# A change to a kernel

A Trainium2 kernel in raw Bass. Each change is traced through the code before it is run; then its result is given, and at the end why.

## The inputs

From the reference program:

~~~python
D_MODEL = 1024
BATCH = 1
SEQ = 256
DEPTH = 1
A_HEADS = 8
A_HEAD_DIM = 64
A_WIDTH = A_HEADS * A_HEAD_DIM
MOBA_BLOCK = 256
MOBA_TOPK = 3
MOBA_Q_CHUNK = 32
B_HEADS = 8
B_NOPE = 64
B_ROPE = 32
B_V = 64
B_WIDTH = B_HEADS * B_V
Q_LORA = 256
KV_LORA = 128
MLA_Q_BLOCK = 128
PEER_HEADS = 8
PEER_NKEYS = 128
PEER_EXPERTS = PEER_NKEYS * PEER_NKEYS
PEER_HALF = 128
PEER_QDIM = 2 * PEER_HALF
PEER_TOPK = 16
PEER_TOKEN_CHUNK = 128
ROPE_THETA = 10000.0
RMS_EPS = 1e-6
IN_WIDTHS = (A_WIDTH, A_WIDTH, A_WIDTH, Q_LORA, KV_LORA, B_ROPE, D_MODEL, D_MODEL)
IN_TOTAL = 3 * A_WIDTH + Q_LORA + KV_LORA + B_ROPE + 2 * D_MODEL
DEPTH_2 = 2
PLE_DIM = 256
N_EVEN = (DEPTH_2 + 1) // 2
N_ODD = DEPTH_2 // 2
A_WIDTH_2 = D_MODEL // 2
A_GROUPS = 4
A_GROUP_DIM = A_WIDTH_2 // A_GROUPS
A_CHUNK = 128
B_HEADS_2 = 4
B_HEAD_DIM = (D_MODEL // 2) // B_HEADS_2
B_WIDTH_2 = B_HEADS_2 * B_HEAD_DIM
B_CONV = 4
B_CHUNK = 64
C_HEADS = 8
C_HEAD_DIM = D_MODEL // (2 * C_HEADS)
Q_BLOCK = 128
def setup_inputs(seed=0):
    out = dict(first_inputs(seed))
    for name, value in second_inputs(seed + 1).items():
        if name != "x":
            out[name + "_2"] = value
    return out
def setup_inputs(seed=0):
    import zlib
    import numpy as np
    out = dict(_drawn_inputs(seed))
    spreads = {}
    factors = {'mix_norm_g': 7.725,
     'q_norm_g': 8.0,
     'kv_norm_g': 8.0,
     'ffn_norm_g': 26.08,
     'gmlp_v_gain_2': 3.643,
     'gdn_a_log_2': 3.092,
     'attn_q_gain_2': 2.991,
     'attn_k_gain_2': 3.301,
     'diff_lambda_2': 5.582,
     'ln_ple_2': 5.002}
    for name, (base, spread) in spreads.items():
        noise = np.random.default_rng([zlib.crc32(name.encode()), seed]).standard_normal(out[name].shape)
        drawn = base * np.exp(spread * noise) if base else spread * noise
        out[name] = __import__('jax').numpy.asarray(drawn.astype(out[name].dtype))
    for name, factor in factors.items():
        out[name] = (out[name] * factor).astype(out[name].dtype)
    return out
~~~

## The kernel

This version passes the check below. Parts that the changes do not touch are left out, as marked.

~~~python
from contextlib import ExitStack
import math
import numpy as np
import concourse.bass as bass
from concourse import mybir
F32 = mybir.dt.float32
F32R = mybir.dt.float32r
BF16 = mybir.dt.bfloat16
U32 = mybir.dt.uint32
I32 = mybir.dt.int32
ACT = mybir.ActivationFunctionType
ALU = mybir.AluOpType
AX_X = mybir.AxisListType.X
P = 128
SEQ, D = 256, 1024
NT = SEQ // P
KD = D // P
# ... lines 18 to 20 left out
A_H, A_DH = 8, 64
B_H, B_NOPE, B_ROPE, B_V = 8, 64, 32, 64
B_DK = B_NOPE + B_ROPE
Q_LORA, KV_LORA = 256, 128
VC_W = 512 + Q_LORA + KV_LORA + B_ROPE
PE_H, NKEYS, TOPK = 8, 128, 16
G_H, G_DK, G_CH = 4, 128, 64
M_G = 4
# ... lines 29 to 34 left out
RING = 4
# ... lines 36 to 39 left out
R_START, R_QUERY, R_LAST, R_EVEN, R_MLP, R_PLE, R_ODD = 0, 1, 2, 3, (4, 7), (5, 8), 6
# ... lines 41 to 54 left out
R_ALL = R_DT + 4
N_FREQ = A_DH // 2 + B_ROPE // 2
ROWS_OVER = -(-R_ALL // SEQ)
def chunk_plan():
    plan, first = [], {}
    def rows(name, src, blocks, c0, width):
        first[name] = len(plan)
        plan.extend((src, "row", k, c0, width) for k in blocks)
    def cols(name, src, blocks):
        first[name] = len(plan)
        plan.extend((src, "col", n, 0, D) for n in blocks)
# ... lines 66 to 74 stand in the diff
    cols("query", "w_query", range(16))
    cols("u", "expert_u", range(NKEYS))
    rows("v", "expert_v", range(NKEYS), 0, D)
# ... lines 78 to 81 left out
    for layer in range(2):
# ... lines 83 to 87 left out
        for f in range(D_FF // P + 1):
            if f < D_FF // P:
                plan.append((f"w_mlp1_{layer}", "col", f, 0, D))
            if f:
                plan.append((f"w_mlp2_{layer}", "row", f - 1, 0, D))
        rows(f"ple{layer}", f"w_ple_{layer}", range(PLE // P), 0, D)
# ... lines 94 to 100 stand in the diff
QUAD = 4
STEPS = SEQ // QUAD
LOOPED = HALF - 4
# ... lines 104 to 126 left out
def share(semaphore, signals):
    base, shared = 0, {}
    for name, count in signals:
        shared[name] = (semaphore, base)
# ... lines 131 to 154 stand in the diff
                          ("o1", 2)]),
    **share("small_pool", [("l2_r", 1), ("v_mean", 1), ("vb", 1), ("v_r", 1), ("gv", 1), ("kd", 1),
                           ("dec_q", 1), ("zg", 1), ("o_r", 2),
# ... lines 158 to 160 left out
def program(nc, ins, out):
    ctx = ExitStack()
    with ctx:
        base = -(-nc.sbuf_base // 32) * 32
# ... lines 165 to 167 left out
        def sem(name):
            name = SHARED.get(name, (name, 0))[0]
            if name not in sems:
                sems[name] = ctx.enter_context(nc.semaphore(name))
            return sems[name]
        def upto(name, value):
            return value + SHARED.get(name, (name, 0))[1]
        KB = 1024
        BIG, HT, MISC = 48 * KB, 176 * KB, 192 * KB
        w_raw = at("w_raw", 0, [P, RING, 1024])
        w_hi = at("w_hi", 16 * KB, [P, RING, 1024], F32R)
        w_lo = at("w_lo", 32 * KB, [P, RING, 1024], F32R)
        hT_hi = at("hT_hi", HT, [P, KD, SEQ], F32R)
        hT_lo = at("hT_lo", HT + 8 * KB, [P, KD, SEQ], F32R)
# ... lines 182 to 187 left out
        ident = small("ident", [P, P])
# ... lines 189 to 212 left out
        rstd = small("rstd", [P, 2])
# ... lines 214 to 221 left out
        stat = small("stat", [P, 64])
# ... lines 223 to 232 left out
        def big(name, kb, shape, dtype=F32):
            assert kb * KB + 4 * int(np.prod(shape[1:])) <= 128 * KB, name
            return at(name, BIG + int(kb * KB), shape, dtype)
# ... lines 236 to 238 left out
        QK = big("QK", 0, [P, NT, 16, 64])
        VC = big("VC", 8, [P, NT, VC_W])
        GA = big("GA", 16, [P, NT, D])
# ... lines 242 to 247 stand in the diff
        QTB = big("QTB", 64, [P, 2 * B_H, SEQ])
        Sm = big("Sm", 80, [P, 2, 3 * P])
        Pr = big("Pr", 83, [P, 2, 3 * P])
        PT = big("PT", 86, [P, 2, 3 * P])
        Y = big("Y", 90, [P, 2, NT, 8, 64])
        rope_t = big("rope_t", 114, [P, NT, 16, 32])
        rope_u = big("rope_u", 109, [P, NT, 16, 32])
        ang = big("ang", 118, [P, NT, 2, N_FREQ])
        ang_k = big("ang_k", 118.75, [P, NT, 2, N_FREQ])
        CN = big("CN", 106, [P, NT, 384])
        mx = big("mx", 119.5, [P, 16, 2])
        sums = big("sums", 119.625, [P, 16, 2])
        M = big("M", 0, [P, NT, D])
        M2 = big("M2", 32, [P, NT, D])
        cT_hi = big("cT_hi", 40, [P, 3, SEQ], F32R)
        cT_lo = big("cT_lo", 43, [P, 3, SEQ], F32R)
        act_e = big("act_e", 0, [P, NKEYS, SEQ])
        QPT = big("QPT", 64, [P, 16, SEQ])
        KST = big("KST", 80, [P, 16, NKEYS])
        SC = big("SC", 88, [P, NT, 16, NKEYS])
        tk_s2 = big("tk_s2", 104, [P, 256])
        tk_v = big("tk_v", 105, [P, NT, 16, TOPK])
# ... lines 270 to 281 left out
        rows = big("rows", 0, [P, R_ALL])
# ... lines 283 to 346 left out
        acc = [ctx.enter_context(nc.psum_tensor(f"acc{i}", [P, 512], F32)) for i in range(4)]
        col = [ctx.enter_context(nc.psum_tensor(f"col{i}", [P, 512], F32)) for i in range(2)]
        mb = [ctx.enter_context(nc.psum_tensor(f"mb{i}", [P, 512], F32)) for i in range(2)]
# ... lines 350 to 359 left out
        def have_rstd(eng, which, t=NT - 1):
            eng.wait_ge(sem("rstd"), NT * which + t + 1)
# ... lines 362 to 368 left out
        sp_a, sp_e, sp_u, sp_l, sp_low, sp_sum = (mb[1][:, 8 * i:8 * i + 8] for i in range(6))
        block = ctx.enter_context(nc.Block())
        def src_of(j):
# ... lines 372 to 377 stand in the diff
            if width == VC_W:
                return [(0, 512), (512, VC_W)]
            if width == 520:
# ... lines 381 to 390 left out
        def acc_full(eng, g, bank):
            if bank < 3:
                eng.wait_ge(sem("acc_full"), 3 * GROUPS.index(g) + bank + 1)
            else:
                used(eng, last_of[g])
        def used(eng, j, i=0):
            eng.wait_ge(sem(f"used{j % RING}"), upto(f"used{j % RING}", j // RING + i + 1))
        @block.sync
        def _(sp):
            sp.dma_start(X[:, 0, :], x_dram[:, 0, :]).then_inc(sem("x0_in"), 16)
            sp.dma_start(cols[:, :], ins["cols"]).then_inc(sem("cols_in"), 16)
            def load(j, src=None, i=0):
                s = j % RING
                use = j // RING + i
                if j >= RING:
# ... lines 406 to 413 stand in the diff
                    sp.dma_start(pos_i[:, :], ins["positions"]).then_inc(sem("pos_in"), 16)
                    sp.dma_start(rows_f[:, :], ins["freqs"].to_broadcast([P, N_FREQ])).then_inc(
                        sem("freq_in"), 16)
                if j == FIRST["query"] + 8:
                    sp.wait_ge(sem("ev_wout"), upto("ev_wout", 4))
                    sp.dma_start(x_spill, X[:, :, :]).then_inc(sem("x_spilled"), 16)
                    sp.dma_start(KST[:, :, :], ins["sub_keys"]).then_inc(sem("keys_in"), 16)
                if j == FIRST["zba"]:
                    used(sp, V0 + 1)
                    sp.wait_ge(sem("x_spilled"), 16)
                    sp.dma_start(XB[:, :, :], x_spill).then_inc(sem("x_back"), 16)
                    sp.wait_ge(sem("gate"), STEPS)
                    sp.dma_start(WST[:, :, :], ins["gmlp_w"]).then_inc(sem("wst_in"), 16)
                    sp.wait_ge(sem("W_lo"), ROWS_OVER)
                    sp.dma_start(rows[:, :], ins["rows"].to_broadcast([P, R_ALL])).then_inc(
                        sem("rows_in"), 16)
                if j in LOOPS:
                    with sp.Fori(0, LOOPS[j]) as i:
                        for q in range(4):
                            name, kind, b = PLAN[j + q][:3]
                            n = i * (PLAN[j + 4 + q][2] - b) + b
                            src = ins[name][n] if kind == "col" else ins[name][bass.ds(n * P, P), :]
# ... lines 436 to 440 left out
            for b in range(4):
                t, c = b // 2, slice((b % 2) * 512, (b % 2 + 1) * 512)
                sp.wait_ge(sem("x_ple1"), upto("x_ple1", b + 1))
                sp.dma_start(out_dram[:, t, c], X[:, t, c]).then_inc(sem("stored"), 16)
            sp.wait_ge(sem("stored"), 64)
            sp.wait_ge(sem("x_spilled"), 16)
        @block.tensor
        def _(pe):
            mm = nc.tensor.matmul
# ... lines 450 to 461 stand in the diff
                            pe.wait_ge(sem(freed), upto(freed, 2 * t + n + 1))
                        mm(o, hi(t), w_hi[:, s, a:b], start=first, stop=False)
                        mm(o, hi(t), w_lo[:, s, a:b], start=False, stop=False)
                        m = mm(o, lo(t), w_hi[:, s, a:b], start=False, stop=last)
                        if last and 2 * t + n < 3:
                            m.then_inc(sem("acc_full"), 1)
                m.then_inc(sem(f"used{s}"), 1)
            def row_group(g, freed, hi=None, lo=None, blocks=None, norm=None, before=None,
                          stream=None):
                j0 = FIRST[g]
                hi = hi or (lambda k: lambda t: hT_hi[:, k, t * P:(t + 1) * P])
                lo = lo or (lambda k: lambda t: hT_lo[:, k, t * P:(t + 1) * P])
                count = last_of[g] - j0 + 1
                for k in range(count):
                    b = k if blocks is None else blocks[k]
                    if norm is not None:
# ... lines 478 to 485 stand in the diff
                chunk_in(j, i)
                wh = w_hi[:, s, :].rearrange("p (k n) -> p k n", k=KD)
# ... lines 488 to 495 left out
                m.then_inc(sem(f"used{s}"), 1)
# ... lines 497 to 511 left out
            def block_in(norm, k):
                pe.wait_ge(sem("hT"), KD * norm + k + 1)
            def fills(name, banks, n0=0):
                for b, parts in enumerate(banks):
                    if b + n0 >= 2:
                        pe.wait_ge(sem(name + "_E"), upto(name + "_E", b + n0 - 1))
                    for c, src in parts:
                        rows_, n = src.shape[1], src.shape[0]
                        m = pe.transpose(mb[b % 2][0:rows_, c:c + n], src, ident[:, :])
                    m.then_inc(sem(name + "_T"), 1)
            pe.wait_ge(sem("ident"), 2)
            for b in range(4):
                for t in range(NT):
                    if b == 0:
                        pe.wait_ge(sem("x1_in" if t else "x0_in"), 16)
# ... lines 527 to 559 stand in the diff
                    return QTA[r, u // 2, :], QTA[r, 4 + u // 2, :]
                return QTB[0:B_DK, u - A_H, :], QTB[0:B_DK, u, :]
# ... lines 562 to 567 stand in the diff
                    sem("scores"), 1)
            def causal_fills(u, probs, done, freed):
                if u >= 2:
                    pe.wait_ge(sem(freed), upto(freed, u - 1))
# ... lines 572 to 574 left out
                m.then_inc(sem(done), 1)
            def values(u, pt, v, o, done):
                mm(o(0), pt[:, 0:P], v(0), start=True, stop=True)
                mm(o(1), pt[:, P:2 * P], v(0), start=True, stop=False)
                mm(o(1), pt[:, 2 * P:3 * P], v(1), start=False, stop=True).then_inc(sem(done), 1)
# ... lines 580 to 608 stand in the diff
                         for kk in range(2) for t in range(NT)] for b in range(4)])
            row_group("wout", "ev_br_b", stream="m")
            raw_T(T_QUERY, "ev_wout")
            for n in range(16):
# ... lines 613 to 619 left out
                col_chunk(FIRST["query"] + n, 0, n % 2, norm=T_QUERY if n == 0 else None,
                          hi=hq_hi, lo=hq_lo)
# ... lines 622 to 646 left out
            def v_round(r, first=False, last=False):
                for q in range(4):
                    n = r * 4 + q
                    hi, lo = (W0_hi, W0_lo) if first and q < 2 else (W_hi, W_lo)
                    pe.wait_ge(sem("W_hi"), n + 1)
                    pe.wait_ge(sem("W_lo"), n + 1)
                    row_chunk(V0 + q, r, lambda t: hi[:, q, t * P:(t + 1) * P],
                              lambda t: lo[:, q, t * P:(t + 1) * P],
                              first and q == 0, last and q == 3,
                              second_half=(lambda: pe.wait_ge(sem("u_gated"), STEPS))
# ... lines 657 to 672 left out
            pe.wait_ge(sem("pk_E"), upto("pk_E", 2))
# ... lines 674 to 725 left out
            pe.wait_ge(sem("fT_A"), upto("fT_A", 4))
# ... lines 727 to 857 left out
                pe.wait_ge(sem("aT_E"), upto("aT_E", h + 1))
# ... lines 859 to 881 left out
        def _(act):
            f = nc.scalar.activation
            counts = {}
            def then(ins, name):
                counts[name] = counts.get(name, 0) + 1
                ins.then_inc(sem(name), 1)
                act.wait_ge(sem(name), upto(name, counts[name]))
# ... lines 889 to 896 left out
            def split_to(j):
                while done[0] < min(j, len(PLAN)):
                    split(done[0])
                    done[0] += 1
# ... lines 901 to 912 left out
                      ACT.Copy, scale=gain_of(turn, k)).then_inc(sem("hT_hi"), 1)
                    if first and k == 1:
                        first()
            def evacuate(g, dst, func, ev, which):
                have_rstd(act, which)
                for t in range(NT):
                    for n in range(2):
                        acc_full(act, g, 2 * t + n)
                        o = dst(t, n)
                        f(o, acc[2 * t + n][:, 0:o.shape[1]], func,
                          scale=rstd[:, t:t + 1]).then_inc(sem(ev), 1)
            halves = lambda m: lambda t, n: m[:, t, n * 512:(n + 1) * 512]
            def stream_hi(name, fills=range(4)):
                for b in fills:
                    act.wait_ge(sem(name + "_T"), upto(name + "_T", b + 1))
                    f(hT_hi[:, 2 * b:2 * b + 2, :].rearrange("p k s -> p (k s)"), mb[b % 2][:, :],
                      ACT.Copy).then_inc(sem(name + "_H"), 1)
# ... lines 930 to 941 left out
            act.wait_ge(sem("angles"), upto("angles", 1))
            f(ang[:, :, :, :], ang[:, :, :, :], ACT.Sin).then_inc(sem("trig"), 1)
            split_to(FIRST["ga"] + 4)
            act.wait_ge(sem("ev_vc"), upto("ev_vc", 4))
            for t in range(NT):
                then(f(junk[:, 0, 0:Q_LORA], VC[:, t, 512:512 + Q_LORA], ACT.Square,
                       accum_out=stat[:, t:t + 1]), "css")
                then(f(junk[:, 0, 0:KV_LORA], VC[:, t, 768:768 + KV_LORA], ACT.Square,
                       accum_out=stat[:, 2 + t:3 + t]), "css")
            f(stat[:, 4:6], stat[:, 0:2], ACT.Sqrt, bias=epsc[:, 0:1], scale=1.0 / Q_LORA).then_inc(
# ... lines 952 to 975 stand in the diff
                if u >= 2:
                    act.wait_ge(sem("pT"), upto("pT", u - 1))
                f(Pr[:, u % 2, 0:P], Sm[:, u % 2, 0:P], ACT.Exp, bias=mx[:, u, 0:1], scale=scale,
                  accum_out=sums[:, u, 0:1]).then_inc(sem("exp0"), 1)
                f(Pr[:, u % 2, P:3 * P], Sm[:, u % 2, P:3 * P], ACT.Exp, bias=mx[:, u, 1:2],
# ... lines 981 to 989 stand in the diff
            row_squares("ev_wout", (0,))
            turned(T_QUERY, hq_hi)
            row_squares("ev_wout", (1,))
            have_rstd(act, R_QUERY)
            f(XN[:, 1, :], X[:, 1, :], ACT.Copy, scale=rstd[:, 1:2]).then_inc(sem("xn1"), 1)
            for n in range(16):
# ... lines 996 to 999 left out
                f(QPT[:, n, :], col[n % 2][:, 0:SEQ], ACT.Copy).then_inc(sem("qp"), 1)
            for b in range(8):
                act.wait_ge(sem("scT"), b + 1)
                f(SC[:, b // 4, 4 * (b % 4):4 * (b % 4) + 4, :].rearrange("p a n -> p (a n)"),
                  mb[b % 2][:, :], ACT.Copy, scale=rstd[:, b // 4:b // 4 + 1]).then_inc(sem("sc"), 1)
# ... lines 1005 to 1027 left out
            act.wait_ge(sem("pk_E"), upto("pk_E", 2))
# ... lines 1029 to 1070 left out
            act.wait_ge(sem("sp"), upto("sp", 1))
# ... lines 1072 to 1084 left out
            act.wait_ge(sem("sp"), upto("sp", 2))
# ... lines 1086 to 1134 left out
                  ACT.Copy).then_inc(sem("fT_A"), 1)
# ... lines 1136 to 1245 left out
            def then(ins, name):
                counts[name] = counts.get(name, 0) + 1
                ins.then_inc(sem(name), 1)
                pool.wait_ge(sem(name), upto(name, counts[name]))
# ... lines 1250 to 1313 left out
                        sem("rstd"), 1)
# ... lines 1315 to 1407 left out
        def _(dve):
            v = nc.vector
            counts = {}
            def then(ins, name="dve"):
                counts[name] = counts.get(name, 0) + 1
                ins.then_inc(sem(name), 1)
                dve.wait_ge(sem(name), upto(name, counts[name]))
            def go(ins, name="dve"):
                counts[name] = counts.get(name, 0) + 1
                ins.then_inc(sem(name), 1)
            def over(ap, shape, axis):
                return ap.unsqueeze(axis).to_broadcast(shape)
# ... lines 1420 to 1429 left out
                        dve.wait_ge(sem("hT_hi"), KD * turn + k + 2)
# ... lines 1431 to 1437 left out
            def stream_T(name, fills=range(4)):
                for b in fills:
                    dve.wait_ge(sem(name + "_H"), upto(name + "_H", b + 1))
                    k = slice(2 * b, 2 * b + 2)
                    v.tensor_tensor(hT_lo[:, k, :].rearrange("p k s -> p (k s)"), mb[b % 2][:, :],
                                    hT_hi[:, k, :].bitcast(F32).rearrange("p k s -> p (k s)"),
                                    ALU.subtract).then_inc(sem(name + "_E"), 1)
            def banks(g):
                for t in range(NT):
                    for n in range(2):
                        acc_full(dve, g, 2 * t + n)
                        yield t, n, acc[2 * t + n]
            def evac(g, dst, which=None):
                if which is not None:
                    have_rstd(dve, which)
                for t, n, a in banks(g):
                    o = dst(t, n)
                    if which is None:
                        i = v.tensor_copy(o, a[:, 0:o.shape[1]])
                    else:
                        i = v.tensor_scalar(o, a[:, 0:o.shape[1]], rstd[:, t:t + 1], None, ALU.mult)
                    (then if (t, n) == (1, 1) else go)(i, "ev_" + g)
            def half(m):
                return lambda t, n: m[:, t, n * 512:(n + 1) * 512]
            def residual(g, old=X):
                for t, n, a in banks(g):
# ... lines 1464 to 1469 left out
                    x.then_inc(sem("ev_" + g), 1)
# ... lines 1471 to 1475 left out
            def first_lo():
                dve.wait_ge(sem("hi0"), 1)
                v.tensor_tensor(w_lo[:, 0, :], w_raw[:, 0, :], w_hi[:, 0, :].bitcast(F32),
                                ALU.subtract).then_inc(sem("lo0"), 1)
# ... lines 1480 to 1494 left out
            for turn in TURN:
                then(v.scalar_tensor_tensor(out=a_flat, in0=k_flat, scalar=-turn, in1=a_flat,
                                            op0=ALU.mult, op1=ALU.add))
            then(v.tensor_scalar(ang[:, :, 1, :], ang[:, :, 1, :], math.pi / 2, None, ALU.add))
# ... lines 1499 to 1512 stand in the diff
                for o, x, y in ((tmp[0], x1, cos), (tmp[1], x2, sin), (tmp[2], x2, cos),
                                (tmp[3], x1, sin)):
                    then(v.tensor_tensor(o, x, y, ALU.mult))
                then(v.tensor_tensor(dst1, tmp[0], tmp[1], ALU.subtract))
                then(v.tensor_tensor(dst2, tmp[2], tmp[3], ALU.add), name)
            dve.wait_ge(sem("trig"), upto("trig", 1))
            rotate(QR[:, :, :, 0:32], QR[:, :, :, 32:64], QK[:, :, :, 0:32], QK[:, :, :, 32:64],
# ... lines 1520 to 1549 stand in the diff
                                               ALU.add, ALU.max, top[:, t:t + 1])
                    if t == 0:
                        go(i)
                then(i)
                then(v.tensor_scalar(top, top, -scale, None, ALU.mult), name)
            def branch_out(br):
                dve.wait_ge(sem("exp"), 8 * br + 8)
                then(v.reciprocal(sums[:, 8 * br:8 * br + 8, :], sums[:, 8 * br:8 * br + 8, :]))
# ... lines 1558 to 1564 stand in the diff
            for u in range(A_H + B_H):
                dve.wait_ge(sem("scores"), u + 1)
                if u >= 2:
# ... lines 1568 to 1582 stand in the diff
                go(v.tensor_tensor(M[:, t, c], M[:, t, c], M2[:, t, c], ALU.add), "merged")
            stream_T("m")
            residual("wout")
            turned(T_QUERY, hq_hi, hq_lo)
            have_rstd(dve, R_QUERY, 0)
            v.tensor_scalar(XN[:, 0, :], X[:, 0, :], rstd[:, 0:1], None, ALU.mult).then_inc(
# ... lines 1589 to 1601 left out
            dve.wait_ge(sem("hT"), KD * (T_EXPERTS + 1))
# ... lines 1603 to 1608 left out
            index = index_ps[:, :].rearrange("p (t n a) -> p t n a", t=NT, n=16)
            first = first_ps.rearrange("p (t h a) -> p t h a", t=NT, h=PE_H)
# ... lines 1611 to 1647 left out
            then(v.tensor_copy(i1T[:, :], mb[0][:, SEQ:2 * SEQ]), "pk_E")
            dve.wait_ge(sem("pk_T"), upto("pk_T", 2))
            then(v.tensor_copy(i2T[:, :], mb[1][:, 0:SEQ]), "pk_E")
# ... lines 1651 to 1732 left out
            then(v.tensor_tensor(sp_e, sp_e, sp_x, ALU.min), "sp")
            def softplus():
                dve.wait_ge(sem("sp_exp"), upto("sp_exp", 1))
                then(v.tensor_scalar(sp_u, sp_e, 1.0, None, ALU.add), "sp")
# ... lines 1737 to 2061 left out
    ins = {k: nc.dram_tensor(f"in_{k}", x.shape, mybir.dt.from_np(x.dtype),
                             kind="ExternalInput").ap() for k, x in arrays.items()}
# ... lines 2064 to 2067 left out
~~~

## The check

Each version is built for the chip and then run in the instruction-level simulator with its race detector on. The run must end, and the outputs must be finite and agree with the reference within bounds. A version can fail by a data race, a semaphore race, a deadlock, NaN or inf, wrong values, a read of memory that it has not written, or a refusal by the build. The simulator fills memory that was never written with NaN and refuses most reads of bytes that still belong to an earlier tile.

## Change 1, to the kernel above

~~~diff
--- before.py
+++ after.py
@@ -66,9 +66,11 @@
     rows("qk", "w_in", range(KD), 0, 1024)
     rows("vc", "w_in", range(KD), 1024, VC_W)
     rows("ga", "w_in", range(KD), 1024 + VC_W, 1024)
-    rows("gb", "w_in", range(KD), 2048 + VC_W, 1024)
     rows("qup", "w_q_up", range(2), 0, B_H * B_DK)
     rows("kvup", "w_kv_up", range(1), 0, B_H * (B_NOPE + B_V))
+    first["gb"] = len(plan)
+    plan.extend(("w_in", "pair", b, 2048 + VC_W + 512 * n, D) for n in range(2)
+                for b in range(KD // 2))
     rows("br_a", "w_branch_a", range(4), 0, D)
     rows("br_b", "w_branch_b", range(4), 0, D)
     rows("wout", "w_out", range(KD), 0, D)
@@ -94,7 +96,7 @@
         rows(f"gate{layer}", f"w_gate_{layer}", range(KD), 0, D)
     return plan, first
 PLAN, FIRST = chunk_plan()
-GROUPS = ["qk", "vc", "ga", "gb", "qup", "kvup", "br_a", "br_b", "wout", "v", "zba", "uv", "out_e",
+GROUPS = ["qk", "vc", "ga", "qup", "kvup", "br_a", "br_b", "wout", "v", "zba", "uv", "out_e",
           "mlp0", "ple0", "gate0", "q1", "k1", "v1", "out_o", "mlp1", "ple1", "gate1"]
 U0, V0 = FIRST["u"], FIRST["v"]
 HALF = NKEYS // 2
@@ -131,24 +133,24 @@
         base += count
     return shared
 SHARED = {
-    **share("acc_read_dve", [("ev_" + g, 4) for g in (
+    **share("acc_read_dve", [("ev_" + g, 2 if g == "kvup" else 4) for g in (
         "qk", "vc", "qup", "kvup", "br_a", "br_b", "wout", "v", "out_e", "mlp0", "ple0", "q1", "k1",
         "v1", "out_o", "mlp1", "ple1")]),
     **share("acc_read_act", [("ev_ga", 4), ("ev_gb", 4), ("ev_zba", 2), ("ev_uv", 4), ("ev_gate0", 4),
                              ("ev_gate1", 4)]),
     **share("x_gated", [("x_ple0", 4), ("x_ple1", 4)]),
-    **share("filled", [("c_T", 2), ("qa_T", 4), ("qb_T", 8), ("pT", 16), ("y_T", 4), ("m_T", 4),
+    **share("filled", [("qa_T", 4), ("c_T", 2), ("pT", 16), ("y_T", 2), ("m_T", 4),
                        ("pk_T", 2), ("tok_T", 6), ("fT_T", 8), ("oc_T", 4), ("qk1_T", 8), ("aT", 8),
                        ("o1_T", 4)]),
-    **share("fill_read_dve", [("qb_E", 4), ("y_E", 4), ("m_E", 4), ("pk_E", 2),
+    **share("fill_read_dve", [("qb_E", 8), ("yA_E", 2), ("y_E", 2), ("m_E", 4), ("pk_E", 2),
                               ("tok_E", 6), ("fT_E", 4), ("oc_E", 4), ("qk1_E", 8), ("o1_E", 4)]),
-    **share("fill_read_act", [("qa_E", 4), ("qb_A", 4), ("pT_E", 16), ("fT_A", 4), ("aT_E", 8)]),
-    **share("stream_hi", [("y_H", 4), ("m_H", 4), ("oc_H", 4), ("o1_H", 4)]),
+    **share("fill_read_act", [("qa_E", 4), ("pT_E", 16), ("fT_A", 4), ("aT_E", 8)]),
+    **share("stream_hi", [("yA_H", 2), ("y_H", 2), ("m_H", 4), ("oc_H", 4), ("o1_H", 4)]),
     **share("small_act", [("trig", 1), ("crms", 2), ("best_exp", 1), ("alog", 1), ("sp_exp", 1), ("beta", 1),
                           ("sp_ln", 1), ("l2_ss", 1), ("egc", 1), ("v_ss", 1), ("qd", 1),
                           ("kbe", 1), ("o_ss", 2),
                           ("lam_exp", 1), ("qk_root", 2), ("o1_ss", 4)]),
-    **share("small_dve", [("angles", 1), ("cn", 1), ("rope_a", 1), ("cT", 3), ("rope_q", 1),
+    **share("small_dve", [("angles", 1), ("rope_a", 1), ("cn", 1), ("cT", 3), ("rope_q", 1),
                           ("rope_k", 1), ("rope_b", 2), ("y", 4), ("best", 1), ("picks", 1),
                           ("x_final", 4), ("sp", 2), ("g_ready", 1), ("k_map", 1),
                           ("q_map", 1), ("kb_map", 1), ("kd_factor", 1), ("y0", 1), ("oc", 2), ("lam_dots", 2),
@@ -242,6 +244,8 @@
         GB = big("GB", 24, [P, NT, D])
         QR = big("QR", 32, [P, NT, 16, 64])
         QTA = big("QTA", 40, [P, 8, SEQ])
+        yA_hi = big("yA_hi", 40, [P, 4, SEQ], F32R)
+        yA_lo = big("yA_lo", 44, [P, 4, SEQ], F32R)
         QB = big("QB", 48, [P, NT, B_H, B_DK])
         KF = big("KF", 54, [P, NT, B_H, B_DK])
         VB = big("VB", 60, [P, NT, B_H, B_V])
@@ -372,6 +376,9 @@
             name, kind, b, c0, width = PLAN[j]
             if kind == "col":
                 return ins[name][b]
+            if kind == "pair":
+                return ins[name][2 * b * P:(2 * b + 2) * P, c0:c0 + 512].rearrange(
+                    "(k p) c -> p k c", p=P)
             return ins[name][b * P:(b + 1) * P, c0:c0 + width]
         def splits_of(j):
             width = PLAN[j][4]
@@ -406,8 +413,10 @@
                     sp.wait_ge(sem(f"hi{s}"), upto(f"hi{s}", use))
                     sp.wait_ge(sem(f"lo{s}"), upto(f"lo{s}", use))
                 width = PLAN[j][4]
-                sp.dma_start(w_raw[:, s, 0:width], src_of(j) if src is None else src).then_inc(
-                    sem(f"raw{s}"), 16)
+                dst = w_raw[:, s, 0:width]
+                if PLAN[j][1] == "pair":
+                    dst = dst.rearrange("p (k c) -> p k c", k=2)
+                sp.dma_start(dst, src_of(j) if src is None else src).then_inc(sem(f"raw{s}"), 16)
             j = 0
             while j < len(PLAN):
                 if j == RING:
@@ -450,12 +459,15 @@
             def chunk_in(j, i=0):
                 pe.wait_ge(sem(f"hi{j % RING}"), upto(f"hi{j % RING}", j // RING + i + 1))
                 pe.wait_ge(sem(f"lo{j % RING}"), upto(f"lo{j % RING}", j // RING + i + 1))
-            def row_chunk(j, i, hi, lo, first, last, freed=None, second_half=None):
+            def row_chunk(j, i, hi, lo, first, last, freed=None, second_half=None, order=range(NT),
+                          t0_freed=None):
                 s = j % RING
                 chunk_in(j, i)
-                for t in range(NT):
+                for t in order:
                     if t and second_half:
                         second_half()
+                    if t == 0 and t0_freed:
+                        pe.wait_ge(sem(t0_freed[0]), upto(*t0_freed))
                     for n, (a, b) in enumerate(splits_of(j)):
                         o = acc[2 * t + n][:, 0:b - a]
                         if first and freed:
@@ -478,8 +490,8 @@
                         block_in(norm, k)
                     if stream and b % 2 == 0:
                         pe.wait_ge(sem(stream + "_E"), upto(stream + "_E", b // 2 + 1))
-                    if before and k == before[0]:
-                        before[1]()
+                    if before and k in before[::2]:
+                        before[before.index(k) + 1]()
                     row_chunk(j0 + k, 0, hi(b), lo(b), k == 0, k == count - 1, freed)
             def col_chunk(j, i, bank, norm=None, hi=hT_hi, lo=hT_lo):
                 s = j % RING
@@ -527,33 +539,22 @@
                     turn_part(T_START, X, t, b)
             row_group("qk", None, norm=T_START)
             row_group("vc", "ev_qk")
-            row_group("ga", "ev_vc")
-            pe.wait_ge(sem("cn"), upto("cn", 1))
-            fills("c", [[(kk * SEQ + t * P, CN[:, t, k * P:(k + 1) * P])
-                         for kk, k in enumerate(ks) for t in range(NT)] for ks in ((0, 1), (2,))])
-            row_group("gb", "ev_ga")
+            def a_maps():
+                pe.wait_ge(sem("rope_a"), upto("rope_a", 1))
+                fills("qa", [[(kk * SEQ + t * P, QR[:, t, 2 * (2 * b + kk):2 * (2 * b + kk) + 2, :]
+                               .rearrange("p h d -> p (h d)")) for kk in range(2) for t in range(NT)]
+                             for b in range(4)])
+            def c_maps():
+                pe.wait_ge(sem("qa_E"), upto("qa_E", 4))
+                pe.wait_ge(sem("cn"), upto("cn", 1))
+                fills("c", [[(kk * SEQ + t * P, CN[:, t, k * P:(k + 1) * P])
+                             for kk, k in enumerate(ks) for t in range(NT)] for ks in ((0, 1), (2,))])
+            row_group("ga", "ev_vc", before=(2, a_maps, 6, c_maps))
             pe.wait_ge(sem("cT"), upto("cT", 3))
-            for g, base, freed in (("qup", 0, "ev_gb"), ("kvup", 2, "ev_qup")):
-                row_group(g, freed,
-                          lambda k, base=base: lambda t: cT_hi[:, base + k, t * P:(t + 1) * P],
-                          lambda k, base=base: lambda t: cT_lo[:, base + k, t * P:(t + 1) * P])
-            pe.wait_ge(sem("rope_a"), upto("rope_a", 1))
-            fills("qa", [[(kk * SEQ + t * P, QR[:, t, 2 * (2 * b + kk):2 * (2 * b + kk) + 2, :]
-                           .rearrange("p h d -> p (h d)")) for kk in range(2) for t in range(NT)]
-                         for b in range(4)])
-            pe.wait_ge(sem("qa_E"), upto("qa_E", 4))
-            pe.wait_ge(sem("rope_b"), upto("rope_b", 2))
-            for b in range(8):
-                if b >= 2:
-                    read = "qb_A" if b % 2 else "qb_E"
-                    pe.wait_ge(sem(read), upto(read, b // 2))
-                for kk in range(2):
-                    for t in range(NT):
-                        m = pe.transpose(mb[b % 2][0:B_DK, kk * SEQ + t * P:kk * SEQ + (t + 1) * P],
-                                         (QB if b < 4 else KF)[:, t, 2 * (b % 4) + kk, :], ident[:, :])
-                m.then_inc(sem("qb_T"), 1)
-            pe.wait_ge(sem("qb_E"), upto("qb_E", 4))
-            pe.wait_ge(sem("qb_A"), upto("qb_A", 4))
+            def from_c(base):
+                return (lambda k: lambda t: cT_hi[:, base + k, t * P:(t + 1) * P],
+                        lambda k: lambda t: cT_lo[:, base + k, t * P:(t + 1) * P])
+            row_group("qup", "ev_ga", *from_c(0))
             def qk_of(u):
                 if u < A_H:
                     r = slice(64 * (u % 2), 64 * (u % 2) + 64)
@@ -562,6 +563,8 @@
             def scores(u):
                 if u >= 2:
                     pe.wait_ge(sem("masked"), u - 1)
+                if u >= A_H and u % 2 == 0:
+                    pe.wait_ge(sem("qb_E"), upto("qb_E", u - A_H + 2))
                 q, k = qk_of(u)
                 mm(col[u % 2][:, 0:P], q[:, 0:P], k[:, 0:P], start=True, stop=True)
                 mm(col[u % 2][:, P:3 * P], q[:, P:2 * P], k, start=True, stop=True).then_inc(
@@ -580,29 +583,89 @@
             def head_values(u):
                 pe.wait_ge(sem("pT_E"), upto("pT_E", u + 1))
                 if u == 0:
-                    pe.wait_ge(sem("ev_kvup"), upto("ev_kvup", 4))
+                    pe.wait_ge(sem("ev_kvup"), upto("ev_kvup", 2))
+                if u == A_H:
+                    pe.wait_ge(sem("y"), upto("y", 2))
                 h = u % 8
                 v = ((lambda kt: VC[:, kt, h * 64:(h + 1) * 64]) if u < A_H else
                      (lambda kt: VB[:, kt, h, :]))
                 values(u, PT[:, u % 2, :], v,
-                       lambda t: acc[2 * (u // 8) + t][:, h * 64:(h + 1) * 64], "pv")
+                       lambda t: acc[t][:, h * 64:(h + 1) * 64], "pv")
+            def b_map(u):
+                b = (u - 4) // 2 + 4 * (u % 2)
+                if b == 0:
+                    pe.wait_ge(sem("rope_q"), upto("rope_q", 1))
+                if b == 4:
+                    pe.wait_ge(sem("rope_b"), upto("rope_b", 2))
+                for kk in range(2):
+                    for t in range(NT):
+                        m = pe.transpose(
+                            mb[(u + 1) % 2][0:B_DK, kk * SEQ + t * P:kk * SEQ + (t + 1) * P],
+                            (QB if b < 4 else KF)[:, t, 2 * (b % 4) + kk, :], ident[:, :])
+                m.then_inc(sem("qb_T"), 1)
+            def y_map(br, b, bank, done):
+                for kk in range(2):
+                    for t in range(NT):
+                        h = 2 * (2 * b + kk)
+                        m = pe.transpose(bank[:, kk * SEQ + t * P:kk * SEQ + (t + 1) * P],
+                                         Y[:, br, t, h:h + 2, :].rearrange("p h d -> p (h d)"),
+                                         ident[:, :])
+                m.then_inc(sem(done), 1)
+            def gate_b(u):
+                j, kk = FIRST["gb"] + u // 2, u % 2
+                s, k = j % RING, 2 * (u // 2 % 4) + u % 2
+                if u == 0:
+                    pe.wait_ge(sem("kv_act"), 2)
+                if kk == 0:
+                    chunk_in(j)
+                w = slice(kk * 512, kk * 512 + 512)
+                for t in range(NT):
+                    if u == 8:
+                        pe.wait_ge(sem("ev_gb"), upto("ev_gb", t + 1))
+                    rows_ = slice(t * P, (t + 1) * P)
+                    mm(acc[2 + t][:, :], hT_hi[:, k, rows_], w_hi[:, s, w], start=u % 8 == 0, stop=False)
+                    mm(acc[2 + t][:, :], hT_hi[:, k, rows_], w_lo[:, s, w], start=False, stop=False)
+                    m = mm(acc[2 + t][:, :], hT_lo[:, k, rows_], w_hi[:, s, w], start=False,
+                           stop=u % 8 == 7)
+                    if u % 8 == 7 and t == 0:
+                        m.then_inc(sem("gb_full"), 1)
+                if kk:
+                    m.then_inc(sem(f"used{s}"), 1)
             scores(0)
             scores(1)
+            row_group("kvup", "ev_qup", *from_c(2))
             for u in range(A_H + B_H):
                 pe.wait_ge(sem("exp"), u + 1)
+                if 5 <= u <= 12:
+                    pe.wait_ge(sem("qb_E"), upto("qb_E", u - 4))
+                if 13 <= u <= 14:
+                    pe.wait_ge(sem("yA_E"), upto("yA_E", u - 12))
                 causal_fills(u, Pr[:, u % 2, :], "pT", "pT_E")
                 if u + 2 < A_H + B_H:
                     scores(u + 2)
                 if u:
                     head_values(u - 1)
+                if 4 <= u <= 11:
+                    b_map(u)
+                if 12 <= u <= 13:
+                    y_map(0, u - 12, mb[(u + 1) % 2], "yA_T")
+                gate_b(u)
             head_values(A_H + B_H - 1)
-            for br in range(2):
-                pe.wait_ge(sem("y"), upto("y", 2 * br + 2))
-                fills("y", [[(kk * SEQ + t * P, Y[:, br, t, 2 * (2 * b + kk):2 * (2 * b + kk) + 2, :]
-                              .rearrange("p h d -> p (h d)")) for kk in range(2) for t in range(NT)]
-                            for b in range(2)], n0=2 * br)
-            row_group("br_a", None, stream="y")
-            row_group("br_b", "ev_br_a", blocks=[4, 5, 6, 7], stream="y")
+            def yb_maps():
+                pe.wait_ge(sem("y"), upto("y", 4))
+                for b in range(2):
+                    y_map(1, b, mb[b], "y_T")
+            pe.wait_ge(sem("yA_E"), upto("yA_E", 2))
+            for k in range(4):
+                if k == 0:
+                    pe.wait_ge(sem("ev_gb"), upto("ev_gb", 4))
+                if k == 2:
+                    yb_maps()
+                row_chunk(FIRST["br_a"] + k, 0, lambda t: yA_hi[:, k, t * P:(t + 1) * P],
+                          lambda t: yA_lo[:, k, t * P:(t + 1) * P], k == 0, k == 3,
+                          order=(1, 0) if k == 0 else range(NT),
+                          t0_freed=("y", 4) if k == 0 else None)
+            row_group("br_b", "ev_br_a", stream="y")
             pe.wait_ge(sem("ev_br_b"), upto("ev_br_b", 4))
             pe.wait_ge(sem("merged"), 4)
             fills("m", [[(kk * SEQ + t * P, M[:, t, (2 * b + kk) * P:(2 * b + kk + 1) * P])
@@ -952,24 +1015,27 @@
                 sem("crms"), 1)
             f(stat[:, 6:8], stat[:, 2:4], ACT.Sqrt, bias=epsc[:, 0:1], scale=1.0 / KV_LORA).then_inc(
                 sem("crms"), 1)
-            split_to(FIRST["gb"] + 4)
-            evacuate("ga", halves(GA), ACT.Sigmoid, "ev_ga", R_START)
-            split_to(FIRST["qup"] + 4)
-            evacuate("gb", halves(GB), ACT.Sigmoid, "ev_gb", R_START)
-            split_to(FIRST["br_a"] + 4)
+            split_to(FIRST["ga"] + 5)
             for b in range(4):
                 act.wait_ge(sem("qa_T"), upto("qa_T", b + 1))
                 f(QTA[:, 2 * b:2 * b + 2, :].rearrange("p a s -> p (a s)"), mb[b % 2][:, :],
                   ACT.Copy).then_inc(sem("qa_E"), 1)
-            for b in range(1, 8, 2):
-                act.wait_ge(sem("qb_T"), upto("qb_T", b + 1))
-                f(QTB[0:B_DK, 2 * b:2 * b + 2, :].rearrange("p a s -> p (a s)"), mb[1][0:B_DK, :],
-                  ACT.Copy).then_inc(sem("qb_A"), 1)
+            split_to(FIRST["qup"] + 3)
+            evacuate("ga", halves(GA), ACT.Sigmoid, "ev_ga", R_START)
+            split_to(FIRST["gb"] + 1)
             def copy_probs(u, dst, full, free, n, signal):
                 act.wait_ge(sem(full), upto(full, n + 1))
                 if n >= 2:
                     act.wait_ge(sem(free), upto(free, n - 1))
                 f(dst[:, n % 2, :], mb[n % 2][:, 0:3 * P], ACT.Copy).then_inc(sem(signal), 1)
+            def gate_b(half):
+                for t in range(NT):
+                    if t == 0:
+                        act.wait_ge(sem("gb_full"), half + 1)
+                    else:
+                        used(act, FIRST["gb"] + 4 * half + 3)
+                    f(GB[:, t, half * 512:(half + 1) * 512], acc[2 + t][:, :], ACT.Copy,
+                      scale=rstd[:, t:t + 1]).then_inc(sem("ev_gb"), 1)
             for u in range(A_H + B_H):
                 scale = (A_DH if u < A_H else B_DK) ** -0.5
                 act.wait_ge(sem("masked"), u + 1)
@@ -981,9 +1047,31 @@
                   scale=scale, accum_out=sums[:, u, 1:2]).then_inc(sem("exp"), 1)
                 if u:
                     copy_probs(u, PT, "pT", "pv", u - 1, "pT_E")
+                if u == 1:
+                    split_to(FIRST["gb"] + 3)
+                    for n in range(2):
+                        acc_full(act, "kvup", 2 + n)
+                        kv = acc[2 + n][:, :].rearrange("p (h d) -> p h d", h=4)
+                        f(KF[:, 1, 4 * n:4 * n + 4, 0:B_NOPE], kv[:, :, 0:B_NOPE], ACT.Copy)
+                        f(VB[:, 1, 4 * n:4 * n + 4, :], kv[:, :, B_NOPE:], ACT.Copy).then_inc(
+                            sem("kv_act"), 1)
+                    split_to(FIRST["gb"] + 4)
+                if u >= 3 and u % 2:
+                    split_to(FIRST["gb"] + 4 + (u - 1) // 2)
+                if u == 8:
+                    gate_b(0)
+                if 12 <= u <= 13:
+                    b = u - 12
+                    act.wait_ge(sem("yA_T"), b + 1)
+                    f(yA_hi[:, 2 * b:2 * b + 2, :].rearrange("p k s -> p (k s)"), mb[(u + 1) % 2][:, :],
+                      ACT.Copy).then_inc(sem("yA_H"), 1)
             copy_probs(0, PT, "pT", "pv", A_H + B_H - 1, "pT_E")
-            stream_hi("y")
+            gate_b(1)
+            split_to(FIRST["br_a"] + 4)
+            stream_hi("y", range(2))
             split_to(FIRST["br_b"] + 4)
+            for t in range(NT):
+                f(GB[:, t, :], GB[:, t, :], ACT.Sigmoid).then_inc(sem("gb_gate"), 1)
             split_to(FIRST["wout"] + 4)
             stream_hi("m")
             split_to(FIRST["query"] + 3)
@@ -1499,14 +1587,6 @@
             then(v.tensor_scalar(a_flat, a_flat, 3.1415925, -3.1415925, ALU.min, ALU.max), "angles")
             evac("qk", lambda t, n: QK[:, t, 8 * n:8 * n + 8, :].rearrange("p h d -> p (h d)"),
                  R_START)
-            evac("vc", lambda t, n: VC[:, t, 512 * n:(512, VC_W)[n]], R_START)
-            dve.wait_ge(sem("crms"), upto("crms", 2))
-            then(v.reciprocal(stat[:, 8:12], stat[:, 4:8]))
-            for t in range(NT):
-                for m, (a, b) in enumerate(((0, Q_LORA), (Q_LORA, Q_LORA + KV_LORA))):
-                    i = v.tensor_scalar(CN[:, t, a:b], VC[:, t, 512 + a:512 + b],
-                                        stat[:, 8 + 2 * m + t:9 + 2 * m + t], None, ALU.mult)
-                    then(i, "cn" if (t, m) == (1, 1) else "dve")
             def rotate(dst1, dst2, x1, x2, shape, axis, f0, f1, tmp, name):
                 cos, sin = (ang[:, :, ph, f0:f1] if axis is None else
                             over(ang[:, :, ph, f0:f1], shape, axis) for ph in (1, 0))
@@ -1520,30 +1600,20 @@
                    [P, NT, 16, 32], 2, 0, 32,
                    [QR[:, :, :, 0:32], rope_t[:, :, :, :], QR[:, :, :, 32:64],
                     rope_u[:, :, :, :]], "rope_a")
+            evac("vc", lambda t, n: VC[:, t, 512 * n:(512, VC_W)[n]], R_START)
+            dve.wait_ge(sem("crms"), upto("crms", 2))
+            then(v.reciprocal(stat[:, 8:12], stat[:, 4:8]))
+            for t in range(NT):
+                for m, (a, b) in enumerate(((0, Q_LORA), (Q_LORA, Q_LORA + KV_LORA))):
+                    i = v.tensor_scalar(CN[:, t, a:b], VC[:, t, 512 + a:512 + b],
+                                        stat[:, 8 + 2 * m + t:9 + 2 * m + t], None, ALU.mult)
+                    then(i, "cn" if (t, m) == (1, 1) else "dve")
             for k in range(3):
                 dve.wait_ge(sem("c_T"), upto("c_T", k // 2 + 1))
                 hi_lo_gain(cT_hi[:, k, :], cT_lo[:, k, :],
                            mb[k // 2][:, (k % 2) * SEQ:(k % 2 + 1) * SEQ],
                            cols[:, C_QN + k:C_QN + k + 1], "cT")
             evac("qup", lambda t, n: QB[:, t, 4 * n:4 * n + 4, :].rearrange("p h d -> p (h d)"))
-            for t, n, a in banks("kvup"):
-                kv = a[:, :].rearrange("p (h d) -> p h d", h=4)
-                then(v.tensor_copy(KF[:, t, 4 * n:4 * n + 4, 0:B_NOPE], kv[:, :, 0:B_NOPE]))
-                then(v.tensor_copy(VB[:, t, 4 * n:4 * n + 4, :], kv[:, :, B_NOPE:]), "ev_kvup")
-            tmp = [rope_t[:, :, 8 * a:8 * a + 8, 16 * b:16 * b + 16] for a in range(2)
-                   for b in range(2)]
-            rotate(QB[:, :, :, 64:80], QB[:, :, :, 80:96], QB[:, :, :, 64:80], QB[:, :, :, 80:96],
-                   [P, NT, 8, 16], 2, 32, 48, tmp, "rope_q")
-            tmp = [rope_t[:, :, a, 0:16] for a in range(6)]
-            rotate(tmp[4], tmp[5], VC[:, :, 896:912], VC[:, :, 912:928], None, None, 32, 48,
-                   tmp[:4], "rope_k")
-            for n in range(2):
-                then(v.tensor_copy(KF[:, :, :, 64 + 16 * n:80 + 16 * n],
-                                   over(tmp[4 + n], [P, NT, 8, 16], 2)), "rope_b")
-            for b in range(0, 8, 2):
-                dve.wait_ge(sem("qb_T"), upto("qb_T", b + 1))
-                then(v.tensor_copy(QTB[0:B_DK, 2 * b:2 * b + 2, :].rearrange("p a s -> p (a s)"),
-                                   mb[0][0:B_DK, :]), "qb_E")
             def masked(dst, src, mask, top, scale, name):
                 for t, (a, b) in enumerate(((0, P), (P, 3 * P))):
                     i = v.tensor_tensor_reduce(dst[:, a:b], src[:, a:b], mask[:, a:b], 1.0, LOWEST,
@@ -1558,7 +1628,7 @@
                 dve.wait_ge(sem("pv"), 8 * br + 8)
                 for t in range(NT):
                     then(v.tensor_tensor(Y[:, br, t, :, :],
-                                         acc[2 * br + t][:, :].rearrange("p (h d) -> p h d", h=8),
+                                         acc[t][:, :].rearrange("p (h d) -> p h d", h=8),
                                          over(sums[:, 8 * br:8 * br + 8, t], [P, 8, 64], 2),
                                          ALU.mult), "y")
             dve.wait_ge(sem("causal"), 3)
@@ -1568,15 +1638,64 @@
                     dve.wait_ge(sem("exp"), u - 1)
                 masked(Sm[:, u % 2, :], col[u % 2], causal, mx[:, u, :],
                        (A_DH if u < A_H else B_DK) ** -0.5, "masked")
-                if u == A_H + 3:
+                if u == 1:
+                    for n in range(2):
+                        acc_full(dve, "kvup", n)
+                        kv = acc[n][:, :].rearrange("p (h d) -> p h d", h=4)
+                        then(v.tensor_copy(KF[:, 0, 4 * n:4 * n + 4, 0:B_NOPE], kv[:, :, 0:B_NOPE]))
+                        then(v.tensor_copy(VB[:, 0, 4 * n:4 * n + 4, :], kv[:, :, B_NOPE:]),
+                             "ev_kvup")
+                if u == 2:
+                    cos, sin = (over(ang[:, :, ph, 32:48], [P, NT, 8, 16], 2) for ph in (1, 0))
+                    q1, q2 = QB[:, :, :, 64:80], QB[:, :, :, 80:96]
+                    k1, k2 = VC[:, :, 896:912], VC[:, :, 912:928]
+                    rq = [rope_t[:, :, 8 * a:8 * a + 8, 16 * b:16 * b + 16] for a in range(2)
+                          for b in range(2)]
+                    rk = [rope_u[:, :, a, 0:16] for a in range(6)]
+                    go(v.tensor_tensor(rq[0], q1, cos, ALU.mult))
+                    go(v.tensor_tensor(rq[1], q2, sin, ALU.mult))
+                if u == 3:
+                    go(v.tensor_tensor(rq[2], q2, cos, ALU.mult))
+                    then(v.tensor_tensor(rq[3], q1, sin, ALU.mult))
+                if u == 4:
+                    go(v.tensor_tensor(q1, rq[0], rq[1], ALU.subtract))
+                    then(v.tensor_tensor(q2, rq[2], rq[3], ALU.add), "rope_q")
+                if u == 5:
+                    kc, ks = ang[:, :, 1, 32:48], ang[:, :, 0, 32:48]
+                    go(v.tensor_tensor(rk[0], k1, kc, ALU.mult))
+                    go(v.tensor_tensor(rk[1], k2, ks, ALU.mult))
+                    go(v.tensor_tensor(rk[2], k2, kc, ALU.mult))
+                    then(v.tensor_tensor(rk[3], k1, ks, ALU.mult))
+                    go(v.tensor_tensor(rk[4], rk[0], rk[1], ALU.subtract))
+                    then(v.tensor_tensor(rk[5], rk[2], rk[3], ALU.add), "rope_k")
+                if u == 6:
+                    dve.wait_ge(sem("dve"), counts["dve"])
+                    for n in range(2):
+                        then(v.tensor_copy(KF[:, :, :, 64 + 16 * n:80 + 16 * n],
+                                           over(rk[4 + n], [P, NT, 8, 16], 2)), "rope_b")
+                if u == A_H + 2:
                     branch_out(0)
+                if 6 <= u <= 13:
+                    b = (u - 6) // 2 + 4 * (u % 2)
+                    dve.wait_ge(sem("qb_T"), u - 5)
+                    then(v.tensor_copy(QTB[0:B_DK, 2 * b:2 * b + 2, :].rearrange("p a s -> p (a s)"),
+                                       mb[(u + 1) % 2][0:B_DK, :]), "qb_E")
+                if 14 <= u <= 15:
+                    b = u - 14
+                    dve.wait_ge(sem("yA_H"), upto("yA_H", b + 1))
+                    v.tensor_tensor(
+                        yA_lo[:, 2 * b:2 * b + 2, :].rearrange("p k s -> p (k s)"), mb[(u + 1) % 2][:, :],
+                        yA_hi[:, 2 * b:2 * b + 2, :].bitcast(F32).rearrange("p k s -> p (k s)"),
+                        ALU.subtract).then_inc(sem("yA_E"), 1)
             branch_out(1)
-            stream_T("y")
+            stream_T("y", range(2))
             for t, n, a in banks("br_a"):
                 c = slice(n * 512, (n + 1) * 512)
                 then(v.tensor_tensor(M[:, t, c], a[:, :], GA[:, t, c], ALU.mult), "ev_br_a")
             for t, n, a in banks("br_b"):
                 c = slice(n * 512, (n + 1) * 512)
+                if n == 0:
+                    dve.wait_ge(sem("gb_gate"), t + 1)
                 v.tensor_tensor(M2[:, t, c], a[:, :], GB[:, t, c], ALU.mult).then_inc(
                     sem("ev_br_b"), 1)
                 dve.wait_ge(sem("ev_br_b"), upto("ev_br_b", 2 * t + n + 1))
~~~

### Trace

1. Hunks in order.
- Plan: `gb` becomes eight "pair" chunks after `kvup`. Chunks are qk 0-7, vc 8-15, ga 16-23, qup 24-25, kvup 26, gb 27-34, br_a 35-38, br_b 39-42. `gb` leaves `GROUPS`.
- Shares: `ev_kvup` 2, `qb_E` 8, `yA_E`, `yA_H`, `y_*` 2. `qb_T`, `yA_T`, `gb_full`, `kv_act`, `gb_gate` stand alone.
- Buffers: `yA_hi` at 40, `yA_lo` at 44, in the big area.
- Loader: pair source and destination rearranged to [P, 2, 512].
- `row_chunk` gains `order` and `t0_freed`; `before` takes several hooks.
- PE: qa and c fills go inside `ga`; `kvup` follows scores(0), scores(1); b maps, yA maps and gate_b enter the head loop; both branches' values use acc[0], acc[1].
- ACT: QTA copies, splits, half of kvup, GB copies, yA_hi, late sigmoid.
- DVE: rope_a before the vc evacuation; kvup, rope, QTB copies and yA_lo inside the head loop; br_b waits for `gb_gate`.

2. Pair chunks. For b=3, n=1 the source is rows 768:1024, columns starting at 2048+VC_W+512, viewed as "p k c" with p=128. The destination is w_raw[:, s, 0:1024] as [P, 2, 512]. Partition is dim 0 on both sides. gate_b(7) uses j=30, k=6+1=7, w=512:1024; gate_b(8) uses j=31, k=0. Weights and hT blocks match.

3. Does removing `gb` from `GROUPS` upset `acc_full`? gate_b never increments `acc_full`, and kvup and br_a each still give three. The br_a order (1, 0) applies only to k=0, so its final increments come in bank order. The computation of `last_of` is left out; nothing is concluded from it.

4. Early section, can it hang? ACT's `split_to(FIRST["ga"] + 5)` splits through chunk 20, whose slot needs chunk 16 used; that is ga k=0, before `a_maps` at k=2. `a_maps` waits `rope_a`, which DVE now issues after `trig` and before the vc evacuation. ACT then serves `qa_T` 1..4. `split_to(27)` needs chunk 22 used (ga k=6), which stands behind `c_maps`; that needs only `qa_E` 4 and `cn`. No cycle.

5. Bytes in the early section. Is anything live in the place where the maps land? `QTA = big("QTA", 40, [P, 8, SEQ])` is 8 x 1 KiB, big offsets 40 to 48. `cT_hi = big("cT_hi", 40, [P, 3, SEQ], F32R)` is 40 to 43 and `cT_lo = big("cT_lo", 43, ...)` is 43 to 46. Neither line is in the diff. Formerly the qup and kvup matmuls read cT before the qa fills, so QTA came after cT was dead.
Now ACT writes QTA[:, 0:8, :] with four `qa_E` increments during ga. `c_maps` has `pe.wait_ge(sem("qa_E"), upto("qa_E", 4))`, then increments `c_T`. DVE waits `c_T` and calls `hi_lo_gain(cT_hi[:, k, :], cT_lo[:, k, :], ...)` for k=0,1,2. These writes cover QTA planes 0 to 5. PE waits `cT` 3 before qup, and scores come after that.

6. Is QTA rewritten before its reads? The only QTA writer is the ACT loop over `qa_T`, and it ran earlier. scores(0) takes `QTA[r, u // 2, :], QTA[r, 4 + u // 2, :]`: plane 0 holds cT_hi[0], plane 4 holds cT_lo[1]. scores(4) reads plane 2 (cT_hi[2]) and plane 6 (intact). scores(7) reads plane 3 (cT_lo[0]) and intact plane 7. So all eight branch-A heads use a wrong query, and heads 0-3 also a wrong key, a small residual. Nothing closes this.

7. Is the overlap a race instead? QTA write -> `qa_E` -> PE -> `c_T` -> DVE write -> `cT` 3 -> PE read is a complete semaphore chain. The bytes were written and finite. The overlap is therefore deterministic wrong data. The yA_hi and yA_lo writes at 40..48 come at u=12 to 15, after scores(7) and after qup and kvup; `yA_T` and `yA_H` order them.

8. Head loop, mb banks. b_map(4) writes mb[1]; head_values(3) first waited `pT_E` 4, so fill 3 was read. causal_fills(5), also mb[1], waits `qb_E` 1. DVE at u=6 reads mb[1] with b=0: matching. At u=11, b=7 uses mb[0], read by DVE at u=13, and u=12 waits `qb_E` 8. y_map(12) uses mb[1], and u=13 waits `yA_E` 1. Banks agree.

9. Does the loop hang? PE u=5 waits `qb_E` 1, produced at DVE u=6 after masked(6), whose scores were issued at PE u=4. Its rope_b needs only DVE work. Head 8's values wait `y` 2 at PE u=9; branch_out(0) runs at DVE u=10, whose scores(10) came at PE u=8, with `pv` 8 given there too. PE u=14 waits `yA_E` 2, from DVE u=15, scores(15) issued at u=13. gate_b(0) waits `kv_act` 2 from ACT u=1, which needs, besides its splits and `kvup`, scores(1) and pT 1. Chunk 31's slot is freed by gate_b(1) and split at ACT u=3; chunk 34 needs gate_b(7) and is split at u=9. No cycle.

10. acc banks. gate_b(0) overwrites acc[2], acc[3] after `kv_act` 2. head_values(0) overwrites acc[0], acc[1] after `ev_kvup` 2. gate_b(8) waits `ev_gb` t+1. br_a's t=1 starts after `ev_gb` 4 and its t=0 after `y` 4. The value groups in acc[1] close before the next start, so the bank-wide clearing of has_written bits does no harm.

11. Same-engine reads on ACT: the sigmoid reads GB that ACT copies wrote, with no direct wait. Before it, `stream_hi("y", range(2))` waits `y_T`, issued by PE after `ev_gb` 4, so completion is established. On DVE, rq[0..3] are covered by the `then` at u=3, and rk[4], rk[5] by `dve.wait_ge(sem("dve"), counts["dve"])` and the `rope_k` wait. q1 and ACT's KF writes are followed by a later signalled instruction on the same engine; the Trainium skill's PSUM page describes strict FIFO queues, and no fault is established there.

12. hT reuse: ACT overwrites hT_hi[0:4] only after `y_T`, which follows gate_b(15) on PE, where matmuls complete in program order. br_b reads blocks 0..3 after `y_E`, matching.

13. Weighing: the one certain fault is the cT write over six QTA planes between QTA's production and the scores. It occurs on every schedule, is fully ordered, and leaves finite numbers because the softmax subtracts its own maximum. The forecast is that the run ends with branch A's attention wrong and the outputs off the reference. A refusal over byte ownership is a lesser possibility.

Verdict before the run: it gives wrong values (chance of passing: 5 in 100).

### Result

The version read memory that it had not written, or went out of bounds.

~~~text
RuntimeError: Attempt to read data for sbuf tensor QTA_100 (id: 57) accessed memory that's potentially conflicting with
  - cT_hi_120 (line 168, 
~~~

## Trying a fix

Step 5 found this: the refused reader, QTA_100, is placed at 40, while the later writer cT_hi_120 also starts there. Line 168 belongs to cT_hi_120, and the message is cut after it. Bytes dead during production of both cT tiles are needed; QK's offsets 0 to 6 supply them after rope_a.

~~~diff
--- before.py
+++ after.py
@@ -264,6 +264,6 @@
         M = big("M", 0, [P, NT, D])
         M2 = big("M2", 32, [P, NT, D])
-        cT_hi = big("cT_hi", 40, [P, 3, SEQ], F32R)
-        cT_lo = big("cT_lo", 43, [P, 3, SEQ], F32R)
+        cT_hi = big("cT_hi", 0, [P, 3, SEQ], F32R)
+        cT_lo = big("cT_lo", 3, [P, 3, SEQ], F32R)
         act_e = big("act_e", 0, [P, NKEYS, SEQ])
         QPT = big("QPT", 64, [P, 16, SEQ])
~~~

QTA keeps 40 to 48 until scores(7), then yA takes it. The two cT tiles occupy 0 to 6: DVE has waited for its last QK reads in rope_a before writing them, and M is written only after br_a, behind kvup on PE. Left-out tiles could still touch these offsets, and the early refusal may have hidden a fault in the head loop. Those risks leave a pass likely, not certain. Chance of passing: 71 in 100.

The patched version passed the check.

The run confirms that the move suffices for the check; it passed in the simulator only, not on a chip. The patch cures the fault: each tile keeps its own bytes while its values are in use. It gives up no overlap and no part of the change, since DVE already finishes rope_a before it writes cT. By the printed lines, `QTB`'s bytes at 64 to 80 would also do, as their first printed write follows kvup.

## Why change 1 failed

The deciding rule comes from the stated check: a read of bytes that still belong to another tile is refused in most cases. Here it was refused although a complete semaphore chain orders the accesses. `QTA` is not written again before the first scores read it, so the bytes never return to it.

Before the change, the qup and kvup matmuls came first and the QTA fills followed, so cT was dead when QTA took its bytes.

A chip would be harmed too (not run): the semaphore chain puts the cT values into branch A's queries and some of its keys on every schedule.

The trace in hindsight. Steps 5 and 6 found the cause and their arithmetic stands. Step 7 holds as well: its chain is complete, and ordered wrong data is what a chip would compute. Step 13 went wrong. It forecast that the run ends with wrong outputs, and it ranked the refusal as "a lesser possibility", although the read is met before any output is compared. The verdict, wrong values, rests on that forecast and missed the kind of failure.

Step 11 also closed without naming the waits. For `q1` and ACT's `KF` writes it leaned on strict FIFO queues and a later signalled instruction on the same engine; queue order alone is not proof of completion, but PE waits for those signals, `rope_q` and `kv_act`, before it reads. Its account of `rk[4]` and `rk[5]` stands, since the printed wait on `counts["dve"]` and the `rope_k` wait cover them. The patched version passed with all those lines unchanged, so the run showed no second fault there.

To carry over. When a change moves the filling of one hand-placed buffer ahead of the last use of another at overlapping offsets, list each write and read by tile name. If a read follows another name's write and the read's own name has not rewritten the bytes since, expect this checker in most cases to refuse the read itself, even where semaphores order everything and the values are finite.
